# A change to a kernel

A Trainium2 kernel in Tile for eight cores. Each change is traced through the code before it is run; then its result is given, and at the end why.

## The inputs

From the reference program:

~~~python
D_MODEL = 1024
BATCH = 1
SEQ = 1024
DEPTH = 1
D_MIX = D_MODEL
D_SSM = D_MIX // 2
SSM_GROUP = 16
N_SSM_GROUPS = D_SSM // SSM_GROUP
SSM_STATE = 64
N_DIR = 2
D_FOURIER = D_MIX - D_SSM
N_FOURIER_HEADS = 4
FOURIER_HEAD_DIM = D_FOURIER // N_FOURIER_HEADS
D_FF = 2816
CONV_WIDTH = 3
RMS_EPS = 1e-6
DT_MIN = 1e-3
DT_MAX = 1e-1
kernel_name = "hymba_style_s5_fnet_convffn_encoder"
_drawn_inputs = setup_float32
def setup_float32(seed: int = 0) -> dict:
    key = jax.random.key(0)
    ks = jax.random.split(key, 24)
    f32 = jnp.float32
    G, P, H = N_SSM_GROUPS, SSM_STATE, SSM_GROUP
    def nrm(k, shape, scale):
        return jax.random.normal(k, shape, f32) * scale
    x = jax.random.normal(ks[0], (BATCH, SEQ, D_MODEL), f32)
    g_mix = 1.0 + nrm(ks[1], (DEPTH, D_MODEL), 0.02)
    w_in = nrm(ks[2], (DEPTH, D_MODEL, D_MIX), D_MODEL ** -0.5)
    ssm_lam_re = -0.5 * jnp.exp(nrm(ks[3], (DEPTH, N_DIR, G, P), 0.05))
    n_idx = jnp.arange(P, dtype=f32)
    ssm_lam_im = math.pi * n_idx + nrm(ks[4], (DEPTH, N_DIR, G, P), 0.01)
    ssm_log_dt = jax.random.uniform(ks[5], (DEPTH, N_DIR, G), f32,
                                    math.log(DT_MIN), math.log(DT_MAX))
    b_scale = (2.0 * H) ** -0.5
    ssm_b_re = nrm(ks[6], (DEPTH, N_DIR, G, P, H), b_scale)
    ssm_b_im = nrm(ks[7], (DEPTH, N_DIR, G, P, H), b_scale)
    c_scale = P ** -0.5
    ssm_c_re = nrm(ks[8], (DEPTH, N_DIR, G, H, P), c_scale)
    ssm_c_im = nrm(ks[9], (DEPTH, N_DIR, G, H, P), c_scale)
    ssm_d = nrm(ks[10], (DEPTH, D_SSM), 1.0)
    w_glu = nrm(ks[11], (DEPTH, D_SSM, D_SSM), D_SSM ** -0.5)
    b_glu = nrm(ks[12], (DEPTH, D_SSM), 0.02)
    w_fourier = nrm(ks[13], (DEPTH, N_FOURIER_HEADS, FOURIER_HEAD_DIM, FOURIER_HEAD_DIM),
                    FOURIER_HEAD_DIM ** -0.5)
    w_out = nrm(ks[14], (DEPTH, D_MIX, D_MODEL), D_MIX ** -0.5)
    g_ffn = 1.0 + nrm(ks[15], (DEPTH, D_MODEL), 0.02)
    w_up = nrm(ks[16], (DEPTH, D_MODEL, 2 * D_FF), D_MODEL ** -0.5)
    conv_w = nrm(ks[17], (DEPTH, CONV_WIDTH, 2 * D_FF), CONV_WIDTH ** -0.5)
    conv_b = nrm(ks[18], (DEPTH, 2 * D_FF), 0.02)
    w_down = nrm(ks[19], (DEPTH, D_FF, D_MODEL), D_FF ** -0.5)
    g_final = 1.0 + nrm(ks[20], (D_MODEL,), 0.02)
    return {
        "x": x, "g_mix": g_mix, "w_in": w_in,
        "ssm_lam_re": ssm_lam_re, "ssm_lam_im": ssm_lam_im, "ssm_log_dt": ssm_log_dt,
        "ssm_b_re": ssm_b_re, "ssm_b_im": ssm_b_im, "ssm_c_re": ssm_c_re, "ssm_c_im": ssm_c_im,
        "ssm_d": ssm_d, "w_glu": w_glu, "b_glu": b_glu, "w_fourier": w_fourier,
        "w_out": w_out, "g_ffn": g_ffn, "w_up": w_up, "conv_w": conv_w, "conv_b": conv_b,
        "w_down": w_down, "g_final": g_final,
    }
def setup_float32(seed=0):
    import zlib
    import numpy as np
    out = dict(_drawn_inputs(seed))
    spreads = {}
    factors = {'g_mix': 4.707,
     'ssm_lam_re': 8.0,
     'b_glu': 8.0,
     'g_ffn': 4.033,
     'conv_b': 4.046,
     'g_final': 2.95}
    for name, (base, spread) in spreads.items():
        noise = np.random.default_rng([zlib.crc32(name.encode()), seed]).standard_normal(out[name].shape)
        drawn = base * np.exp(spread * noise) if base else spread * noise
        out[name] = __import__('jax').numpy.asarray(drawn.astype(out[name].dtype))
    for name, factor in factors.items():
        out[name] = (out[name] * factor).astype(out[name].dtype)
    return out
def setup_inputs():
    return {k: jnp.asarray(v).astype(jnp.bfloat16) for k, v in setup_float32(0).items()}
~~~

## The kernel

This version passes the check below. Parts that the changes do not touch are left out, as marked.

~~~python
import math
import ml_dtypes
import numpy as np
import concourse.bass as bass
from concourse import mybir
from concourse.kernels.custom_comms.mesh import (
    tile_mesh_allgather_device,
    tile_mesh_alltoall_device,
)
AF = mybir.ActivationFunctionType
ALU = mybir.AluOpType
BF = mybir.dt.bfloat16
F32 = mybir.dt.float32
ALL = ("core_a", "core_b", "hbm")
GROUPS = [list(range(8))]
TWO_PI = 2.0 * math.pi
NFF = 22
EPS = 1e-6
MAGIC = 12582912.0
TURN = 2.0 * math.pi * (1 - 1e-6)
C_ID, C_CC, C_SC, C_IOTA, C_ALT = 0, 128, 256, 384, 512
C_END = 514
def input_shard_spec():
    return {
        "ssm_lam_re": (None, None, ALL, None),
        "ssm_lam_im": (None, None, ALL, None),
        "ssm_log_dt": (None, None, ALL),
        "ssm_b_re": (None, None, ALL, None, None),
        "ssm_b_im": (None, None, ALL, None, None),
        "ssm_c_re": (None, None, ALL, None, None),
        "ssm_c_im": (None, None, ALL, None, None),
        "ssm_d": (None, ALL),
        "w_fourier": (None, ("core_a", "core_b"), None, "hbm"),
    }
def _constants():
    c = np.zeros((128, C_END), np.float64)
    p = np.arange(128)
# ... lines 38 to 50 left out
    edge[1, :7, 129] = 1
    b = ml_dtypes.bfloat16
    return [np.ascontiguousarray(v).astype(b) for v in (c, cs, edge)]
def kernel(tc, ins, outs):
    nc = tc.nc
    V, S, G, T = nc.vector, nc.scalar, nc.gpsimd, nc.tensor
    out = outs[0]
    c_np, cs_np, ed_np = _constants()
    cst_d = nc.inline_tensor(c_np, "cst")
    cs_d = nc.inline_tensor(cs_np, "cstab")
    ed_d = nc.inline_tensor(ed_np, "edge")
    pid = nc.sync.partition_id()
    x_d = ins["x"]
    with tc.sbuf_pool(name="wp", bufs=1) as wp, tc.psum_pool(name="ps", bufs=8) as pp:
        def ps(shape, dt=F32):
            return pp.tile(shape, dt, tag="b", name="b")
        sp = wp
        def sb(shape, dt, name, pool=None):
            return (pool or sp).tile(shape, dt, name=name, tag=name)
        NE, ND = 4, 3
        wupg = [sb([128, 8, 256], BF, f"wupg{i}", wp) for i in range(NE)]
        wupv = [sb([128, 8, 256], BF, f"wupv{i}", wp) for i in range(NE)]
        wdn = [sb([128, 2, 1024], BF, f"wdn{i}", wp) for i in range(ND)]
        wout = sb([128, 8, 1024], BF, "wout", wp)
        wglu = sb([128, 4, 512], BF, "wglu", wp)
        cst = sb([128, C_END], BF, "cst_sb", wp)
        gfin = sb([128, 1024], BF, "gfin", wp)
        vec = sb([128, 188], F32, "vec", wp)
        bgh = sb([128, 4], F32, "bgh", wp)
        xown = sb([128, 1024], BF, "xown", wp)
        xh = sb([128, 1024], BF, "xh", wp)
        hsel = sb([128, 130], BF, "hsel", wp)
        zz = sb([64, 8, 130], BF, "zz", wp)
        yf = sb([64, 8, 130], BF, "yf", wp)
        rz = sb([64, 8, 130], BF, "rz", wp)
        rf = sb([64, 8, 130], BF, "rf", wp)
        zP = sb([128, 4, 130], BF, "zP", wp)
        fP = sb([128, 4, 130], BF, "fP", wp)
        zg = sb([128, 4, 130], BF, "zg", wp)
        gt = sb([128, 4, 130], BF, "gt", wp)
        ones = sb([128, 128], BF, "ones", wp)
        hT = sb([128, 8, 130], BF, "hT", wp)
        hg = sb([128, 8, 130], BF, "hg", wp)
        hn = sb([128, 8, 130], BF, "hn", wp)
        sq = sb([128, 8, 130], BF, "sq", wp)
        mhalf = sb([128, 8], F32, "mhalf", wp)
        dum = sb([128, 2], F32, "dum", wp)
        ident = cst[:, C_ID : C_ID + 128]
        with tc.sbuf_pool(name="fp", bufs=1) as fp:
            sp = fp
            xr = sb([128, 8, 1024], BF, "xr")
            xT = sb([128, 8, 8, 128], BF, "xT")
            pst = sb([128, 128], BF, "pst")
            ld4 = sb([128, 2], BF, "ld4")
            V.memset(pst[:], 0.0)
            V.memset(dum[:], 0.0)
            S.dma_start(out=ld4[64:68, :], in_=ins["ssm_log_dt"][0].rearrange("d g -> g d"))
            S.dma_start(
                out=pst[0:4, :].rearrange("g (d p) -> g d p", d=2),
                in_=ins["ssm_lam_re"][0].rearrange("d g p -> g d p"),
            )
            S.dma_start(
                out=pst[32:36, :].rearrange("g (d p) -> g d p", d=2),
                in_=ins["ssm_lam_im"][0].rearrange("d g p -> g d p"),
            )
            S.activation(dum[:, 0:1], dum[:, 1:2], AF.Exp)
            nc.sync.dma_start(out=cst[:], in_=cst_d[:, :])
            xv = x_d[0].rearrange("(c j) d -> c j d", j=8)
            for j in range(8):
                nc.sync.dma_start(out=xr[:, j, :], in_=xv[:, j, :])
                if j == 3:
                    win = sb([128, 8, 192], BF, "win")
                    w_in = ins["w_in"][0].rearrange("(k p) c -> p k c", p=128)
                    nc.sync.dma_start(
                        out=win[:, :, 64:192], in_=w_in[:, :, bass.ds((pid // 2) * 128 + 512, 128)]
                    )
                    nc.sync.dma_start(out=win[:, :, 0:64], in_=w_in[:, :, bass.ds(pid * 64, 64)])
            bst = sb([128, 2, 4, 16], BF, "bst")
            for ri, nm in enumerate(("ssm_b_re", "ssm_b_im")):
                for d in range(2):
                    G.dma_start(
                        out=bst[64 * d : 64 * d + 64, ri],
                        in_=ins[nm][0, d].rearrange("g p h -> p g h"),
                    )
            wf = sb([128, 64], BF, "wf")
            G.dma_start(out=wf[:], in_=ins["w_fourier"][0, 0])
            gmx = sb([128, 8], BF, "gmx")
            G.dma_start(out=gmx[:], in_=ins["g_mix"][0].rearrange("(k p) -> p k", p=128))
            cstg = sb([64, 2, 2, 64], BF, "cstg")
            for ri, nm in enumerate(("ssm_c_re", "ssm_c_im")):
                G.dma_start(
                    out=cstg[:, ri], in_=ins[nm][0].rearrange("d g h p -> (g h) d p")
                )
            dcol = sb([128, 4], BF, "dcol")
            for j in range(8):
                G.dma_start(
                    out=dcol[16 * j : 16 * j + 16, :], in_=ins["ssm_d"][0].rearrange("(g h) -> h g", h=16)
                )
            cs = sb([128, 8, 1024], BF, "cs")
            for h in range(2):
                nc.sync.dma_start(out=cs[:, 4 * h : 4 * h + 4], in_=cs_d[:, 4 * h : 4 * h + 4, :])
            nc.sync.dma_start(out=wglu[:], in_=ins["w_glu"][0].rearrange("(k p) c -> p k c", p=128))
            nc.sync.dma_start(out=xown[:], in_=x_d[0, bass.ds(pid * 128, 128), :])
            nc.sync.dma_start(out=wout[:], in_=ins["w_out"][0].rearrange("(k p) c -> p k c", p=128))
            wu = ins["w_up"][0].rearrange("(k p) c -> p k c", p=128)
            wd = ins["w_down"][0].rearrange("(t p) c -> p t c", p=128)
            def load_up(i):
                nc.sync.dma_start(out=wupg[i][:], in_=wu[:, :, 256 * i : 256 * i + 256])
                nc.sync.dma_start(
                    out=wupv[i][:], in_=wu[:, :, 2816 + 256 * i : 2816 + 256 * i + 256]
                )
            def load_dn(i):
                nc.sync.dma_start(out=wdn[i][:], in_=wd[:, 2 * i : 2 * i + 2, :])
            for i in range(NE):
                load_up(i)
                if i < ND:
                    load_dn(i)
            V.memset(ones[:], 1.0)
            V.memset(zz[:, 0, 0:1], 0.0)
            V.memset(zz[:, 7, 129:130], 0.0)
            V.memset(yf[:, 0, 0:1], 0.0)
            V.memset(yf[:, 7, 129:130], 0.0)
            V.memset(mhalf[:], -0.5)
            X = sb([128, 2, 4, 128], BF, "X")
            V.memset(X[0:64, :, :, 0:1], 0.0)
            V.memset(X[64:128, :, :, 127:128], 0.0)
            bpad = sb([128, 2, 4, 240], BF, "bpad")
            CW = sb([128, 2, 4, 17, 16], BF, "CW")
            G.memset(bpad[:], 0.0)
            G.memset(CW[0:64, :, :, 0:8, :], 0.0)
            G.memset(CW[64:128, :, :, 9:17, :], 0.0)
            vA = sb([128, 128], BF, "vA")
            vB = sb([128, 128], BF, "vB")
            cw_rows = ins["conv_w"][0].rearrange("k (t p) -> (k t) p", p=128)
            V.memset(xh[:], 0.0)
            V.memset(hsel[:], 0.0)
            pid_g = G.partition_id()
            NQ = 9
            BLt = {}
            def params():
                V.tensor_copy(
                    pst[64:68, :].rearrange("g (d p) -> g d p", d=2),
                    ld4[64:68, :].unsqueeze(2).to_broadcast([4, 2, 64]),
                )
                pps = ps([128, 128], BF)
                T.transpose(pps[:], pst[:], ident)
                prm = sb([128, 3, 4], F32, "prm")
                V.tensor_copy(prm[:], pps[:, 0:96].rearrange("p (k c) -> p k c", k=3)[:, :, 0:4])
# ... lines 199 to 251 left out
                BSH = [128, 2, 4, 16]
# ... lines 253 to 261 left out
                BL = sb([128, 2, 4, 128], BF, "BL")
                m1 = sb([128, 2, 4, 144], F32, "m1")
                m2 = sb([128, 2, 4, 144], F32, "m2")
                SH = [128, 4, 8, 16]
                def bc_b(ri):
                    return bb[:, ri].unsqueeze(2).to_broadcast(SH)
                def bc_p(ri):
                    return pwb[:, ri].rearrange("p j g -> p g j").unsqueeze(3).to_broadcast(SH)
                def v4(m):
                    return m[:, :, 0:128].rearrange("p g (j h) -> p g j h", h=16)
                G.tensor_mul(v4(m2[:, 0]), bc_b(1), bc_p(1))
# ... lines 273 to 283 left out
                BT = sb([128, 2, 4, 128], BF, "BT")
# ... lines 285 to 302 left out
                cc = sb([128, 2, 4, 16], F32, "cc")
                V.tensor_copy(cc[:].rearrange("p r g h -> p r (g h)"), c_ps[:])
                CO = sb([128, 2, 4, 8, 16], BF, "CO")
                SQ = [128, 4, NQ, 16]
                def bc_c(ri):
                    return cc[:, ri].unsqueeze(2).to_broadcast(SQ)
                def bc_q(ri):
                    return pw[:, ri].rearrange("p q g -> p g q").unsqueeze(3).to_broadcast(SQ)
                def v9(m):
                    return m.rearrange("p g (j h) -> p g j h", h=16)
                G.tensor_mul(v9(m2[:, 0]), bc_c(1), bc_q(1))
# ... lines 314 to 330 left out
            def weights():
# ... lines 332 to 334 left out
                AB = sb([128, 128], BF, "AB")
# ... lines 336 to 358 left out
            gp, gw = params(), weights()
            def adv(g, n=1):
                for _ in range(n):
                    next(g, None)
            def x_tile(j):
                tp = ps([128, 8, 128], BF)
                for k in range(8):
                    T.transpose(tp[:, k, :], xr[:, j, 128 * k : 128 * k + 128], ident)
                S.activation(sq[:].rearrange("p a b -> p (a b)")[:, 0:1024], xr[:, j, :], AF.Square, accum_out=ss[:, j : j + 1])
                V.tensor_copy(xT[:, j], tp[:])
            def rstd(h):
                s_ = slice(4 * h, 4 * h + 4)
                V.tensor_scalar(rinv[:, s_], ss[:, s_], 1.0 / 1024, EPS, ALU.mult, ALU.add)
                G.tensor_tensor(rinv[:, s_], rinv[:, s_], mhalf[:, 0:4], ALU.pow)
# ... lines 373 to 393 left out
            adv(gw)
            x_tile(7)
            rstd(1)
            utok = sb([128, 4, 8, 16], BF, "utok")
            pq = sb([128, 8, 128], BF, "pq")
            for jp in range(4):
                pj = ps([128, 2, 192])
                for jj in range(2):
                    for k in range(8):
# ... lines 403 to 406 left out
                V.tensor_mul(
                    utok[:, :, 2 * jp : 2 * jp + 2, :].rearrange("c g j h -> c j g h"),
                    pj[:, :, 0:64].rearrange("c j (g h) -> c j g h", h=16),
                    rinv[:, 2 * jp : 2 * jp + 2].unsqueeze(2).unsqueeze(3).to_broadcast([128, 2, 4, 16]),
# ... lines 411 to 415 left out
            for g in range(4):
                T.transpose(u_ps[:, g, :], utok[:, g].rearrange("c j h -> c (j h)"), ident)
            U = sb([128, 4, 128], BF, "U")
            V.tensor_copy(U[:], u_ps[:])
            adv(gp, 10)
            BT, rt, rdec, CO = (BLt[n] for n in ("BT", "rt", "rdec", "CO"))
            e_ps = [ps([128, 4, 128]) for _ in range(2)]
            E = sb([128, 2, 4, 128], BF, "E")
            for ri in range(2):
                for g in range(4):
                    T.matmul(e_ps[ri][0:64, g, :], BT[:, ri, g, 0:64], U[:, g, :], start=True, stop=True)
                    T.matmul(e_ps[ri][64:128, g, :], BT[:, ri, g, 64:128], U[:, g, ::-1], start=True, stop=True)
                S.copy(E[:, ri], e_ps[ri][:])
            k_ps = ps([128, 4, 128])
            for g in range(4):
                n = 0
                for j in range(8):
                    for ri in range(2):
                        T.matmul(
                            k_ps[:, g, :],
                            bpad[:, ri, g, 112 - 16 * j : 240 - 16 * j],
                            CW[:, ri, g, 8 - j : 16 - j, :].rearrange("p q h -> p (q h)"),
                            start=n == 0,
                            stop=n == 15,
# ... lines 440 to 452 left out
            Z = sb([128, 2, 4, 128], BF, "Z")
            def scan(ri):
                V.tensor_tensor_scan(
                    Z[:, ri].rearrange("p g c -> p (g c)"),
                    rdec[:].rearrange("p g c -> p (g c)"),
                    zin[:, ri].rearrange("p g c -> p (g c)"),
                    0.0,
                    ALU.mult,
                    ALU.add,
                )
# ... lines 463 to 478 left out
            KM = sb([128, 4, 128], BF, "KM")
# ... lines 480 to 531 left out
            V.tensor_copy(yf[:, 1:8, 0:1], yf[:, 0:7, 128:129])
            V.tensor_copy(yf[:, 0:7, 129:130], yf[:, 1:8, 1:2])
            tile_mesh_alltoall_device(tc, rf[:], yf[:], replica_groups=GROUPS)
            G.dma_start(out=vA[:], in_=cw_rows[0:128, :])
            G.dma_start(out=vB[0:4, :], in_=cw_rows[128:132, :])
            G.dma_start(out=vB[4:48, :], in_=ins["conv_b"][0].rearrange("(t p) -> t p", p=128))
            G.dma_start(out=vB[48:56, :], in_=ins["g_ffn"][0].rearrange("(t p) -> t p", p=128))
            G.dma_start(out=vB[56:60, :], in_=ins["b_glu"][0].rearrange("(t p) -> t p", p=128))
            G.dma_start(out=gfin[:], in_=ins["g_final"].rearrange("(o d) -> o d", o=1).to_broadcast([128, 1024]))
            G.dma_start(out=xh[0:1, :], in_=x_d[0, bass.ds((pid_g * 128 + 1023) % 1024, 1), :])
            G.dma_start(out=xh[1:2, :], in_=x_d[0, bass.ds((pid_g * 128 + 128) % 1024, 1), :])
            G.dma_start(out=hsel[0:2, :].unsqueeze(1), in_=ed_d[:, bass.ds(pid_g, 1), :])
            vps = ps([128, 256], BF)
            T.transpose(vps[:, 0:128], vA[:], ident)
            T.transpose(vps[:, 128:188], vB[0:60, :], cst[0:60, C_ID : C_ID + 60])
            V.tensor_copy(vec[:], vps[:, 0:188])
            S.mul(bgh[:], vec[:, 184:188], 0.5)
        lp_cm = tc.sbuf_pool(name="lp", bufs=1, reuse_waits="tile")
        with lp_cm as lp:
            for i in range(11):
                if i >= NE:
                    wupg.append(sb([128, 8, 256], BF, f"wupg{i}", lp))
                    wupv.append(sb([128, 8, 256], BF, f"wupv{i}", lp))
                    load_up(i)
                if i >= ND:
                    wdn.append(sb([128, 2, 1024], BF, f"wdn{i}", lp))
                    load_dn(i)
            hb = [ps([128, 3, 130]) for _ in range(3)]
            def hps(m):
                return hb[m // 3][:, m % 3, :]
            for m in range(8):
                T.matmul(
                    hps(m), xh[:, 128 * m : 128 * m + 128], hsel[:], start=m % 3 == 0, stop=False,
                    skip_group_check=True,
                )
                T.matmul(
                    hps(m)[:, 1:129], xown[:, 128 * m : 128 * m + 128], ident, start=False, stop=False,
                    skip_group_check=True,
                )
            rzv = rz[:].rearrange("p (i two) f -> p two i f", two=2)
# ... lines 572 to 580 left out
            for k in range(4):
                for m in range(8):
                    T.matmul(
                        hps(m), wout[:, k, 128 * m : 128 * m + 128], zg[:, k, :], start=False, stop=False,
                        skip_group_check=True,
                    )
            V.tensor_copy(fP[0:64], rfv[:, 0])
            V.tensor_copy(fP[64:128], rfv[:, 1])
            for m in range(8):
                for k in range(4):
                    T.matmul(
                        hps(m), wout[:, 4 + k, 128 * m : 128 * m + 128], fP[:, k, :], start=False, stop=k == 3,
                        skip_group_check=True,
                    )
                S.activation(sq[:, m, :], hps(m), AF.Square)
                V.tensor_copy(hT[:, m, :], hps(m))
                V.tensor_scalar_mul(hg[:, m, :], hps(m), vec[:, 176 + m : 177 + m])
            s_ps = ps([128, 2])
            rh = sb([128, 2], F32, "rh", wp)
            V.memset(rh[:], 1.0)
            for m in range(8):
                T.matmul(s_ps[:, 0:1], sq[:, m, 0:128], ones[:, 0:1], start=m == 0, stop=m == 7)
            for m in range(8):
                T.matmul(s_ps[0:2, 1:2], sq[:, m, 128:130], ones[:, 0:1], start=m == 0, stop=m == 7)
            V.tensor_scalar(rh[:, 0:1], s_ps[:, 0:1], 1.0 / 1024, EPS, ALU.mult, ALU.add)
            V.tensor_scalar(rh[0:2, 1:2], s_ps[0:2, 1:2], 1.0 / 1024, EPS, ALU.mult, ALU.add)
            G.tensor_tensor(rh[:], rh[:], mhalf[:, 0:2], ALU.pow)
            dgh = sb([128, 130], BF, "dgh", wp)
            V.tensor_scalar_mul(dgh[:, 0:128], ident, rh[:, 0:1])
            V.tensor_scalar_mul(dgh[0:2, 128:130], cst[0:2, C_ID : C_ID + 2], rh[0:2, 1:2])
            rbh = ps([128, 130])
            T.matmul(rbh[:, 0:128], ones[:], dgh[:, 0:128], start=True, stop=True)
            T.matmul(rbh[:, 128:130], ones[0:2, :], dgh[0:2, 128:130], start=True, stop=True)
            for m in range(8):
                V.tensor_mul(hn[:, m, :], hg[:, m, :], rbh[:])
            op = wp
            o_ps = [ps([128, 512]) for _ in range(2)]
            for h in range(2):
                for m in range(4):
                    T.matmul(
                        o_ps[h][:, 128 * m : 128 * m + 128], hT[:, 4 * h + m, 1:129], ident, start=m == 0, stop=False,
                        skip_group_check=True,
                    )
            with tc.sbuf_pool(name="op", bufs=1) as op:
                for i in range(NFF):
                    u_p = ps([128, 2, 130])
                    for b, w in enumerate((wupg, wupv)):
                        for k in range(8):
                            T.matmul(
                                u_p[:, b, :], w[i // 2][:, k, 128 * (i % 2) : 128 * (i % 2) + 128], hn[:, k, :],
                                start=k == 0, stop=k == 7,
                            )
                    cv = op.tile([128, 2, 128], F32, tag="cv", name="cv", bufs=3)
                    ga = op.tile([128, 128], F32, tag="ga", name="ga", bufs=3)
                    hh = op.tile([128, 128], BF, tag="hh", name="hh", bufs=3)
                    for b in range(2):
                        t = i + 22 * b
                        S.activation(
                            cv[:, b, :], u_p[:, b, 1:129], AF.Identity,
                            bias=vec[:, 132 + t : 133 + t], scale=vec[:, 44 + t : 45 + t],
                        )
                        V.scalar_tensor_tensor(
                            cv[:, b, :], u_p[:, b, 0:128], vec[:, t : t + 1], cv[:, b, :], ALU.mult, ALU.add
                        )
                        V.scalar_tensor_tensor(
                            cv[:, b, :], u_p[:, b, 2:130], vec[:, 88 + t : 89 + t], cv[:, b, :], ALU.mult, ALU.add
                        )
                    S.activation(ga[:], cv[:, 0, :], AF.Gelu_apprx_tanh)
                    V.tensor_mul(hh[:], ga[:], cv[:, 1, :])
                    for h in range(2):
                        T.matmul(
                            o_ps[h][:], hh[:], wdn[i // 2][:, i % 2, 512 * h : 512 * h + 512], start=False,
                            stop=i == NFF - 1, skip_group_check=True,
                        )
                fs = op.tile([128, 2], F32, name="fs")
                for h in range(2):
                    jf = op.tile([128, 512], BF, tag="jf", name="jf", bufs=2)
                    S.activation(jf[:], o_ps[h][:], AF.Square, accum_out=fs[:, h : h + 1])
                fr = op.tile([128, 1], F32, name="fr")
                V.tensor_add(fr[:], fs[:, 0:1], fs[:, 1:2])
                V.tensor_scalar(fr[:], fr[:], 1.0 / 1024, EPS, ALU.mult, ALU.add)
                G.tensor_tensor(fr[:], fr[:], mhalf[:, 0:1], ALU.pow)
                of = op.tile([128, 1024], BF, name="of")
                for h in range(2):
                    V.scalar_tensor_tensor(
                        of[:, 512 * h : 512 * h + 512], o_ps[h][:], fr[:], gfin[:, 512 * h : 512 * h + 512],
                        ALU.mult, ALU.mult,
                    )
                ga_ = op.tile([128, 8, 1024], BF, name="gath")
                tile_mesh_allgather_device(tc, ga_[:], of[:], "R p f -> S p R f", replica_groups=GROUPS)
                nc.sync.dma_start(out=out[0].rearrange("(r p) d -> p r d", p=128), in_=ga_[:])
~~~

## The check

Each version is built for the chip and then run in the instruction-level simulator with its race detector on. The run must end, and the outputs must be finite and agree with the reference within bounds. A version can fail by a data race, a semaphore race, a deadlock, NaN or inf, wrong values, a read of memory that it has not written, or a refusal by the build. The simulator fills memory that was never written with NaN and refuses most reads of bytes that still belong to an earlier tile. Tile gives a tile its slot at its first write; tiles of one tag take their slots in the order in which the code first writes them, while other ready work may be reordered; a deadlock over slots is found when the kernel is built.

## Change 1, to the kernel above

~~~diff
--- before.py
+++ after.py
@@ -3,10 +3,9 @@
 import numpy as np
 import concourse.bass as bass
 from concourse import mybir
-from concourse.kernels.custom_comms.mesh import (
-    tile_mesh_allgather_device,
-    tile_mesh_alltoall_device,
-)
+from concourse.kernels.custom_comms.mesh import tile_mesh_alltoall_device
+from concourse.libnrt import get_dma_mask_from_physical
+from concourse.replica_groups import PhysicalAddress, logical_to_physical_core_id
 AF = mybir.ActivationFunctionType
 ALU = mybir.AluOpType
 BF = mybir.dt.bfloat16
@@ -14,7 +13,8 @@
 ALL = ("core_a", "core_b", "hbm")
 GROUPS = [list(range(8))]
 TWO_PI = 2.0 * math.pi
-NFF = 22
+NFF = 11
+NOWN = 3
 EPS = 1e-6
 MAGIC = 12582912.0
 TURN = 2.0 * math.pi * (1 - 1e-6)
@@ -51,6 +51,10 @@
     edge[1, :7, 129] = 1
     b = ml_dtypes.bfloat16
     return [np.ascontiguousarray(v).astype(b) for v in (c, cs, edge)]
+def _route(arm, rank):
+    base = arm.logical - arm.logical % 8
+    dst = logical_to_physical_core_id(base + rank)
+    return PhysicalAddress.from_phys(dst), get_dma_mask_from_physical(arm.pa.phys, dst)
 def kernel(tc, ins, outs):
     nc = tc.nc
     V, S, G, T = nc.vector, nc.scalar, nc.gpsimd, nc.tensor
@@ -67,15 +71,12 @@
         sp = wp
         def sb(shape, dt, name, pool=None):
             return (pool or sp).tile(shape, dt, name=name, tag=name)
-        NE, ND = 4, 3
-        wupg = [sb([128, 8, 256], BF, f"wupg{i}", wp) for i in range(NE)]
-        wupv = [sb([128, 8, 256], BF, f"wupv{i}", wp) for i in range(NE)]
-        wdn = [sb([128, 2, 1024], BF, f"wdn{i}", wp) for i in range(ND)]
+        wup = [sb([128, 2, 1408], BF, f"wup{k}", wp) for k in range(8)]
         wout = sb([128, 8, 1024], BF, "wout", wp)
         wglu = sb([128, 4, 512], BF, "wglu", wp)
         cst = sb([128, C_END], BF, "cst_sb", wp)
         gfin = sb([128, 1024], BF, "gfin", wp)
-        vec = sb([128, 188], F32, "vec", wp)
+        vec = sb([128, 100], F32, "vec", wp)
         bgh = sb([128, 4], F32, "bgh", wp)
         xown = sb([128, 1024], BF, "xown", wp)
         xh = sb([128, 1024], BF, "xh", wp)
@@ -92,6 +93,7 @@
         hT = sb([128, 8, 130], BF, "hT", wp)
         hg = sb([128, 8, 130], BF, "hg", wp)
         hn = sb([128, 8, 130], BF, "hn", wp)
+        hp = sb([128, 8, 130], BF, "hp", wp)
         sq = sb([128, 8, 130], BF, "sq", wp)
         mhalf = sb([128, 8], F32, "mhalf", wp)
         dum = sb([128, 2], F32, "dum", wp)
@@ -115,16 +117,13 @@
             )
             S.activation(dum[:, 0:1], dum[:, 1:2], AF.Exp)
             nc.sync.dma_start(out=cst[:], in_=cst_d[:, :])
-            xv = x_d[0].rearrange("(c j) d -> c j d", j=8)
-            for j in range(8):
-                nc.sync.dma_start(out=xr[:, j, :], in_=xv[:, j, :])
-                if j == 3:
-                    win = sb([128, 8, 192], BF, "win")
-                    w_in = ins["w_in"][0].rearrange("(k p) c -> p k c", p=128)
-                    nc.sync.dma_start(
-                        out=win[:, :, 64:192], in_=w_in[:, :, bass.ds((pid // 2) * 128 + 512, 128)]
-                    )
-                    nc.sync.dma_start(out=win[:, :, 0:64], in_=w_in[:, :, bass.ds(pid * 64, 64)])
+            win = sb([128, 8, 192], BF, "win")
+            w_in = ins["w_in"][0].rearrange("(k p) c -> p k c", p=128)
+            wf = sb([128, 64], BF, "wf")
+            gmx = sb([128, 8], BF, "gmx")
+            G.dma_start(out=wf[:], in_=ins["w_fourier"][0, 0])
+            nc.sync.dma_start(out=win[:, :, 64:192], in_=w_in[:, :, bass.ds((pid // 2) * 128 + 512, 128)])
+            G.dma_start(out=gmx[:], in_=ins["g_mix"][0].rearrange("(k p) -> p k", p=128))
             bst = sb([128, 2, 4, 16], BF, "bst")
             for ri, nm in enumerate(("ssm_b_re", "ssm_b_im")):
                 for d in range(2):
@@ -132,39 +131,51 @@
                         out=bst[64 * d : 64 * d + 64, ri],
                         in_=ins[nm][0, d].rearrange("g p h -> p g h"),
                     )
-            wf = sb([128, 64], BF, "wf")
-            G.dma_start(out=wf[:], in_=ins["w_fourier"][0, 0])
-            gmx = sb([128, 8], BF, "gmx")
-            G.dma_start(out=gmx[:], in_=ins["g_mix"][0].rearrange("(k p) -> p k", p=128))
             cstg = sb([64, 2, 2, 64], BF, "cstg")
             for ri, nm in enumerate(("ssm_c_re", "ssm_c_im")):
-                G.dma_start(
+                S.dma_start(
                     out=cstg[:, ri], in_=ins[nm][0].rearrange("d g h p -> (g h) d p")
                 )
+            xv = x_d[0].rearrange("(c j) d -> c j d", j=8)
+            for j in range(8):
+                nc.sync.dma_start(out=xr[:, j, :], in_=xv[:, j, :])
+                if j == 1:
+                    nc.sync.dma_start(out=win[:, :, 0:64], in_=w_in[:, :, bass.ds(pid * 64, 64)])
             dcol = sb([128, 4], BF, "dcol")
-            for j in range(8):
-                G.dma_start(
-                    out=dcol[16 * j : 16 * j + 16, :], in_=ins["ssm_d"][0].rearrange("(g h) -> h g", h=16)
-                )
+            dc1 = sb([16, 4], BF, "dc1")
+            G.dma_start(out=dc1[:], in_=ins["ssm_d"][0].rearrange("(g h) -> h g", h=16))
             cs = sb([128, 8, 1024], BF, "cs")
             for h in range(2):
                 nc.sync.dma_start(out=cs[:, 4 * h : 4 * h + 4], in_=cs_d[:, 4 * h : 4 * h + 4, :])
+            vB = sb([128, 128], BF, "vB")
+            half = pid % 2
+            cw_rows = ins["conv_w"][0].flatten_outer_dims() if False else ins["conv_w"][0].rearrange("k c -> (k c)")
+            cw_rows = cw_rows.rearrange("(q s t p) -> s q t p", s=2, t=11, p=128)
+            cb_rows = ins["conv_b"][0].rearrange("(q s t p) -> s q t p", s=2, t=11, p=128)
+            for q in range(6):
+                nc.sync.dma_start(out=vB[11 * q : 11 * q + 11, :].unsqueeze(0), in_=cw_rows[bass.ds(half, 1), q])
+            for q in range(2):
+                nc.sync.dma_start(
+                    out=vB[66 + 11 * q : 77 + 11 * q, :].unsqueeze(0), in_=cb_rows[bass.ds(half, 1), q]
+                )
+            nc.sync.dma_start(out=vB[88:96, :], in_=ins["g_ffn"][0].rearrange("(t p) -> t p", p=128))
+            nc.sync.dma_start(out=vB[96:100, :], in_=ins["b_glu"][0].rearrange("(t p) -> t p", p=128))
+            V.memset(xh[:], 0.0)
+            V.memset(hsel[:], 0.0)
+            nc.sync.dma_start(out=xh[0:1, :], in_=x_d[0, bass.ds((pid * 128 + 1023) % 1024, 1), :])
+            nc.sync.dma_start(out=xh[1:2, :], in_=x_d[0, bass.ds((pid * 128 + 128) % 1024, 1), :])
+            nc.sync.dma_start(out=hsel[0:2, :].unsqueeze(1), in_=ed_d[:, bass.ds(pid, 1), :])
+            nc.sync.dma_start(out=xown[:], in_=x_d[0, bass.ds(pid * 128, 128), :])
             nc.sync.dma_start(out=wglu[:], in_=ins["w_glu"][0].rearrange("(k p) c -> p k c", p=128))
-            nc.sync.dma_start(out=xown[:], in_=x_d[0, bass.ds(pid * 128, 128), :])
-            nc.sync.dma_start(out=wout[:], in_=ins["w_out"][0].rearrange("(k p) c -> p k c", p=128))
-            wu = ins["w_up"][0].rearrange("(k p) c -> p k c", p=128)
-            wd = ins["w_down"][0].rearrange("(t p) c -> p t c", p=128)
-            def load_up(i):
-                nc.sync.dma_start(out=wupg[i][:], in_=wu[:, :, 256 * i : 256 * i + 256])
-                nc.sync.dma_start(
-                    out=wupv[i][:], in_=wu[:, :, 2816 + 256 * i : 2816 + 256 * i + 256]
-                )
-            def load_dn(i):
-                nc.sync.dma_start(out=wdn[i][:], in_=wd[:, 2 * i : 2 * i + 2, :])
-            for i in range(NE):
-                load_up(i)
-                if i < ND:
-                    load_dn(i)
+            wo = ins["w_out"][0].rearrange("(k p) c -> p k c", p=128)
+            for h in range(4):
+                nc.sync.dma_start(out=wout[:, 2 * h : 2 * h + 2], in_=wo[:, 2 * h : 2 * h + 2])
+            nc.sync.dma_start(out=gfin[:], in_=ins["g_final"].rearrange("(o d) -> o d", o=1).to_broadcast([128, 1024]))
+            wu = ins["w_up"][0].rearrange("(k p) (b s c) -> s k p b c", p=128, b=2, s=2)
+            wd = ins["w_down"][0].rearrange("(s t p) c -> s t p c", s=2, p=128)
+            for k in range(8):
+                for b in range(2):
+                    nc.sync.dma_start(out=wup[k][:, b, :].unsqueeze(0), in_=wu[bass.ds(half, 1), k, :, b, :])
             V.memset(ones[:], 1.0)
             V.memset(zz[:, 0, 0:1], 0.0)
             V.memset(zz[:, 7, 129:130], 0.0)
@@ -176,15 +187,9 @@
             V.memset(X[64:128, :, :, 127:128], 0.0)
             bpad = sb([128, 2, 4, 240], BF, "bpad")
             CW = sb([128, 2, 4, 17, 16], BF, "CW")
-            G.memset(bpad[:], 0.0)
-            G.memset(CW[0:64, :, :, 0:8, :], 0.0)
-            G.memset(CW[64:128, :, :, 9:17, :], 0.0)
-            vA = sb([128, 128], BF, "vA")
-            vB = sb([128, 128], BF, "vB")
-            cw_rows = ins["conv_w"][0].rearrange("k (t p) -> (k t) p", p=128)
-            V.memset(xh[:], 0.0)
-            V.memset(hsel[:], 0.0)
-            pid_g = G.partition_id()
+            V.memset(bpad[:], 0.0)
+            V.memset(CW[0:64, :, :, 0:8, :], 0.0)
+            V.memset(CW[64:128, :, :, 9:17, :], 0.0)
             NQ = 9
             BLt = {}
             def params():
@@ -394,7 +399,7 @@
             adv(gw)
             x_tile(7)
             rstd(1)
-            utok = sb([128, 4, 8, 16], BF, "utok")
+            utok = gt[:].rearrange("p a b -> p (a b)")[:, 0:512].rearrange("p (g j h) -> p g j h", g=4, j=8)
             pq = sb([128, 8, 128], BF, "pq")
             for jp in range(4):
                 pj = ps([128, 2, 192])
@@ -426,6 +431,11 @@
                     T.matmul(e_ps[ri][0:64, g, :], BT[:, ri, g, 0:64], U[:, g, :], start=True, stop=True)
                     T.matmul(e_ps[ri][64:128, g, :], BT[:, ri, g, 64:128], U[:, g, ::-1], start=True, stop=True)
                 S.copy(E[:, ri], e_ps[ri][:])
+            dsl = zP[0:16, 0, 0:128].rearrange("p (j h) -> p j h", h=16)
+            V.tensor_copy(dsl, cst[0:16, C_ID : C_ID + 16].unsqueeze(1).to_broadcast([16, 8, 16]))
+            d_ps = ps([128, 4])
+            T.matmul(d_ps[:], zP[0:16, 0, 0:128], dc1[:], start=True, stop=True)
+            V.tensor_copy(dcol[:], d_ps[:])
             k_ps = ps([128, 4, 128])
             for g in range(4):
                 n = 0
@@ -532,30 +542,16 @@
             V.tensor_copy(yf[:, 1:8, 0:1], yf[:, 0:7, 128:129])
             V.tensor_copy(yf[:, 0:7, 129:130], yf[:, 1:8, 1:2])
             tile_mesh_alltoall_device(tc, rf[:], yf[:], replica_groups=GROUPS)
-            G.dma_start(out=vA[:], in_=cw_rows[0:128, :])
-            G.dma_start(out=vB[0:4, :], in_=cw_rows[128:132, :])
-            G.dma_start(out=vB[4:48, :], in_=ins["conv_b"][0].rearrange("(t p) -> t p", p=128))
-            G.dma_start(out=vB[48:56, :], in_=ins["g_ffn"][0].rearrange("(t p) -> t p", p=128))
-            G.dma_start(out=vB[56:60, :], in_=ins["b_glu"][0].rearrange("(t p) -> t p", p=128))
-            G.dma_start(out=gfin[:], in_=ins["g_final"].rearrange("(o d) -> o d", o=1).to_broadcast([128, 1024]))
-            G.dma_start(out=xh[0:1, :], in_=x_d[0, bass.ds((pid_g * 128 + 1023) % 1024, 1), :])
-            G.dma_start(out=xh[1:2, :], in_=x_d[0, bass.ds((pid_g * 128 + 128) % 1024, 1), :])
-            G.dma_start(out=hsel[0:2, :].unsqueeze(1), in_=ed_d[:, bass.ds(pid_g, 1), :])
-            vps = ps([128, 256], BF)
-            T.transpose(vps[:, 0:128], vA[:], ident)
-            T.transpose(vps[:, 128:188], vB[0:60, :], cst[0:60, C_ID : C_ID + 60])
-            V.tensor_copy(vec[:], vps[:, 0:188])
-            S.mul(bgh[:], vec[:, 184:188], 0.5)
-        lp_cm = tc.sbuf_pool(name="lp", bufs=1, reuse_waits="tile")
-        with lp_cm as lp:
-            for i in range(11):
-                if i >= NE:
-                    wupg.append(sb([128, 8, 256], BF, f"wupg{i}", lp))
-                    wupv.append(sb([128, 8, 256], BF, f"wupv{i}", lp))
-                    load_up(i)
-                if i >= ND:
-                    wdn.append(sb([128, 2, 1024], BF, f"wdn{i}", lp))
-                    load_dn(i)
+            vps = ps([128, 100], BF)
+            T.transpose(vps[:], vB[0:100, :], cst[0:100, C_ID : C_ID + 100])
+            V.tensor_copy(vec[:], vps[:])
+            S.mul(bgh[:], vec[:, 96:100], 0.5)
+        with tc.sbuf_pool(name="lp", bufs=1, reuse_waits="tile") as lp:
+            wdn = []
+            for t in range(NFF):
+                wdn.append(sb([128, 1024], BF, f"wdn{t}", lp))
+                nc.sync.dma_start(out=wdn[t][:].unsqueeze(0), in_=wd[bass.ds(half, 1), t])
+            gath = sb([128, 8, 1024], BF, "gath", lp)
             hb = [ps([128, 3, 130]) for _ in range(3)]
             def hps(m):
                 return hb[m // 3][:, m % 3, :]
@@ -594,7 +590,7 @@
                     )
                 S.activation(sq[:, m, :], hps(m), AF.Square)
                 V.tensor_copy(hT[:, m, :], hps(m))
-                V.tensor_scalar_mul(hg[:, m, :], hps(m), vec[:, 176 + m : 177 + m])
+                V.tensor_scalar_mul(hg[:, m, :], hps(m), vec[:, 88 + m : 89 + m])
             s_ps = ps([128, 2])
             rh = sb([128, 2], F32, "rh", wp)
             V.memset(rh[:], 1.0)
@@ -613,59 +609,106 @@
             T.matmul(rbh[:, 128:130], ones[0:2, :], dgh[0:2, 128:130], start=True, stop=True)
             for m in range(8):
                 V.tensor_mul(hn[:, m, :], hg[:, m, :], rbh[:])
-            op = wp
-            o_ps = [ps([128, 512]) for _ in range(2)]
+            def to_peer(cc, dst, src):
+                for arm in tc.SwitchCoreId([mybir.EngineType.Pool], n=128):
+                    pa, mask = _route(arm, (arm.logical % 8) ^ 1)
+                    cc.remote_dma(
+                        dst, src, remote_sem=cc.sems[0], pid=pa.pnc, routing_id=pa.rid, dma_engine_mask=mask
+                    )
+                cc.wait_inc(cc.sems[0], 16, acquire=[dst])
+            with tc.collective(
+                replica_groups=GROUPS, shared_outs=[hp[:]], sems=1, alternate_barrier_sems=True
+            ) as cc:
+                to_peer(cc, hp[:], hn[:])
+            op = lp
+            o_ps = [ps([128, 512]) for _ in range(4)]
             for h in range(2):
                 for m in range(4):
                     T.matmul(
-                        o_ps[h][:, 128 * m : 128 * m + 128], hT[:, 4 * h + m, 1:129], ident, start=m == 0, stop=False,
+                        o_ps[h][:, 128 * m : 128 * m + 128], hT[:, 4 * h + m, 1:129], ident,
+                        start=m == 0, stop=False, skip_group_check=True,
+                    )
+            ps_out = sb([128, 1024], BF, "ps_out", lp)
+            ps_in = sb([128, 1024], BF, "ps_in", lp)
+            def ffn(i, src, acc, first, last):
+                u_p = ps([128, 2, 130])
+                for b in range(2):
+                    for k in range(8):
+                        T.matmul(
+                            u_p[:, b, :], wup[k][:, b, 128 * i : 128 * i + 128], src[:, k, :],
+                            start=k == 0, stop=k == 7,
+                        )
+                cv = op.tile([128, 2, 128], F32, tag="cv", name="cv", bufs=3)
+                ga = op.tile([128, 128], F32, tag="ga", name="ga", bufs=3)
+                hh = op.tile([128, 128], BF, tag="hh", name="hh", bufs=3)
+                for b in range(2):
+                    t = i + 11 * b
+                    S.activation(
+                        cv[:, b, :], u_p[:, b, 1:129], AF.Identity,
+                        bias=vec[:, 66 + t : 67 + t], scale=vec[:, 22 + t : 23 + t],
+                    )
+                    V.scalar_tensor_tensor(
+                        cv[:, b, :], u_p[:, b, 0:128], vec[:, t : t + 1], cv[:, b, :], ALU.mult, ALU.add
+                    )
+                    V.scalar_tensor_tensor(
+                        cv[:, b, :], u_p[:, b, 2:130], vec[:, 44 + t : 45 + t], cv[:, b, :], ALU.mult, ALU.add
+                    )
+                S.activation(ga[:], cv[:, 0, :], AF.Gelu_apprx_tanh)
+                V.tensor_mul(hh[:], ga[:], cv[:, 1, :])
+                for h in range(2):
+                    T.matmul(
+                        acc[h][:], hh[:], wdn[i][:, 512 * h : 512 * h + 512], start=first, stop=last,
                         skip_group_check=True,
                     )
-            with tc.sbuf_pool(name="op", bufs=1) as op:
-                for i in range(NFF):
-                    u_p = ps([128, 2, 130])
-                    for b, w in enumerate((wupg, wupv)):
-                        for k in range(8):
-                            T.matmul(
-                                u_p[:, b, :], w[i // 2][:, k, 128 * (i % 2) : 128 * (i % 2) + 128], hn[:, k, :],
-                                start=k == 0, stop=k == 7,
-                            )
-                    cv = op.tile([128, 2, 128], F32, tag="cv", name="cv", bufs=3)
-                    ga = op.tile([128, 128], F32, tag="ga", name="ga", bufs=3)
-                    hh = op.tile([128, 128], BF, tag="hh", name="hh", bufs=3)
-                    for b in range(2):
-                        t = i + 22 * b
-                        S.activation(
-                            cv[:, b, :], u_p[:, b, 1:129], AF.Identity,
-                            bias=vec[:, 132 + t : 133 + t], scale=vec[:, 44 + t : 45 + t],
-                        )
-                        V.scalar_tensor_tensor(
-                            cv[:, b, :], u_p[:, b, 0:128], vec[:, t : t + 1], cv[:, b, :], ALU.mult, ALU.add
-                        )
-                        V.scalar_tensor_tensor(
-                            cv[:, b, :], u_p[:, b, 2:130], vec[:, 88 + t : 89 + t], cv[:, b, :], ALU.mult, ALU.add
-                        )
-                    S.activation(ga[:], cv[:, 0, :], AF.Gelu_apprx_tanh)
-                    V.tensor_mul(hh[:], ga[:], cv[:, 1, :])
+            for i in range(NOWN):
+                ffn(i, hn, o_ps[0:2], False, False)
+            for i in range(NFF):
+                ffn(i, hp, o_ps[2:4], i == 0, i == NFF - 1)
+            S.copy(ps_out[:, 0:512], o_ps[2][:])
+            V.tensor_copy(ps_out[:, 512:1024], o_ps[3][:])
+            with tc.collective(
+                replica_groups=GROUPS, shared_outs=[ps_in[:]], sems=1, alternate_barrier_sems=True
+            ) as cc:
+                to_peer(cc, ps_in[:], ps_out[:])
+            for i in range(NOWN, NFF):
+                if i == NFF - 1:
                     for h in range(2):
                         T.matmul(
-                            o_ps[h][:], hh[:], wdn[i // 2][:, i % 2, 512 * h : 512 * h + 512], start=False,
-                            stop=i == NFF - 1, skip_group_check=True,
+                            o_ps[h][:], ident, ps_in[:, 512 * h : 512 * h + 512], start=False, stop=False,
+                            skip_group_check=True,
                         )
-                fs = op.tile([128, 2], F32, name="fs")
-                for h in range(2):
-                    jf = op.tile([128, 512], BF, tag="jf", name="jf", bufs=2)
-                    S.activation(jf[:], o_ps[h][:], AF.Square, accum_out=fs[:, h : h + 1])
-                fr = op.tile([128, 1], F32, name="fr")
-                V.tensor_add(fr[:], fs[:, 0:1], fs[:, 1:2])
-                V.tensor_scalar(fr[:], fr[:], 1.0 / 1024, EPS, ALU.mult, ALU.add)
-                G.tensor_tensor(fr[:], fr[:], mhalf[:, 0:1], ALU.pow)
-                of = op.tile([128, 1024], BF, name="of")
-                for h in range(2):
-                    V.scalar_tensor_tensor(
-                        of[:, 512 * h : 512 * h + 512], o_ps[h][:], fr[:], gfin[:, 512 * h : 512 * h + 512],
-                        ALU.mult, ALU.mult,
-                    )
-                ga_ = op.tile([128, 8, 1024], BF, name="gath")
-                tile_mesh_allgather_device(tc, ga_[:], of[:], "R p f -> S p R f", replica_groups=GROUPS)
-                nc.sync.dma_start(out=out[0].rearrange("(r p) d -> p r d", p=128), in_=ga_[:])
+                ffn(i, hn, o_ps[0:2], False, i == NFF - 1)
+            fs = op.tile([128, 2], F32, name="fs")
+            jf = op.tile([128, 1024], BF, name="jf")
+            og = op.tile([128, 1024], F32, name="og")
+            S.activation(jf[:, 0:512], o_ps[0][:], AF.Square, accum_out=fs[:, 0:1])
+            S.activation(jf[:, 512:1024], o_ps[1][:], AF.Square, accum_out=fs[:, 1:2])
+            for h in range(2):
+                V.tensor_mul(og[:, 512 * h : 512 * h + 512], o_ps[h][:], gfin[:, 512 * h : 512 * h + 512])
+            fr = op.tile([128, 1], F32, name="fr")
+            V.tensor_add(fr[:], fs[:, 0:1], fs[:, 1:2])
+            V.tensor_scalar(fr[:], fr[:], 1.0 / 1024, EPS, ALU.mult, ALU.add)
+            G.tensor_tensor(fr[:], fr[:], mhalf[:, 0:1], ALU.pow)
+            of = op.tile([128, 1024], BF, name="of")
+            V.tensor_scalar_mul(of[:, 0:512], og[:, 0:512], fr[:])
+            S.mul(of[:, 512:1024], og[:, 512:1024], fr[:])
+            with tc.collective(
+                replica_groups=GROUPS, shared_outs=[gath[:]], sems=1, alternate_barrier_sems=True
+            ) as cc:
+                for arm in tc.SwitchCoreId([mybir.EngineType.Pool], n=128):
+                    r = arm.logical % 8
+                    if r:
+                        pa, mask = _route(arm, 0)
+                        cc.remote_dma(
+                            gath[:, r, :], of[:], remote_sem=cc.sems[0], pid=pa.pnc, routing_id=pa.rid,
+                            dma_engine_mask=mask,
+                        )
+                    else:
+                        cc.wait_entry_barrier(synchronizes=[gath[:]])
+                        n = sum(bin(get_dma_mask_from_physical(
+                            logical_to_physical_core_id(arm.logical + q), arm.pa.phys)).count("1") for q in range(1, 8))
+                        cc.wait_inc(cc.sems[0], n, acquire=[gath[:]])
+            nc.sync.dma_start(out=out[0, 0:128, :], in_=of[:])
+            nc.sync.dma_start(
+                out=out[0, 128:1024, :].rearrange("(r p) d -> p r d", p=128), in_=gath[:, 1:8, :]
+            )
~~~

### Trace

1. Hunks in order.
- Imports and `_route`: physical addressing and a DMA-engine mask per destination.
- `NFF = 11`, `NOWN = 3`: each core holds half of the feed-forward columns.
- `wup` (eight tiles) replaces `wupg`, `wupv` and the early `wdn`. `vec` shrinks to 100 columns and `hp` is added.
- Input loads are reordered. `win`, `wf` and `gmx` move up, `dcol` is built from `dc1`, and `vB` is loaded early by halves.
- `xh`, `hsel` and `gfin` loads move to the sync queue; the memsets of `bpad` and `CW` move from GpSimd to VectorE.
- `utok` becomes a view of `gt`; `zP` is scratch for a replication matmul into `d_ps`.
- The late vector loads go; one transpose builds `vec`.
- Pool `lp` holds eleven `wdn` tiles, `gath` and the `op` tiles.
- `hn` is exchanged with the neighbouring core, `ffn` runs on `hn` and `hp`, and partial sums are exchanged through `ps_out` and `ps_in`.
- The all-gather becomes a send to rank 0, followed by two output DMAs.

2. Space. The early weights were 8·4096 + 3·4096 = 45056 bytes per partition; `wup` is 8·5632 = 45056. `hp` adds 2080, `vec` loses 352, and `vA` and the separate `utok` lose 256 and 1024. `lp` loses seven pairs of up tiles at 4096 each and gains `gath` at 16384, which the old `op` pool also held. Growth is small, and the total cannot be formed because `params` and `weights` are partly left out.

3. Do the half-column loads agree with the columns used? `"(k p) (b s c) -> s k p b c"` gives c = 5632/4 = 1408 = 11·128. `ffn` slices `128 * i` for i = 0, 5, 10, ending at 1408. The taps use q = 0..5 as (k, b), so `vec` columns 0..21, 22..43 and 44..65 are the three taps. Bias is 66..87, `g_ffn` 88..95 and `b_glu` 96..99. For i = 10, b = 1, t = 21 and the bias column is 87. Indices close.

4. Can `unsqueeze(0)` on an SBUF destination misplace rows? `wup[k][:, b, :].unsqueeze(0)` puts a size-1 dim before the partitions. The Trainium skill's DMA page warns that partition steps in a non-leading dim mis-address. It says nothing of a leading dim of count 1, which may be dropped before lowering. This remains a modest risk, shared by `vB`, `wup` and `wdn`.

5. `dcol`: `dsl` holds sixteen identity columns repeated eight times, so `T.matmul(d_ps[:], zP[0:16, 0, 0:128], dc1[:], ...)` gives row p the value `dc1[p % 16]`, what the eight DMAs placed. K is 16 on both operands. `zP` is scratch before its later use, and Tile orders that. Lines that read `dcol` are left out.

6. `utok`: `gt` has 4·130 = 520 elements; the view takes 512 as 4·8·16. The `gt` tile is tracked, so later writers wait for the transposes. `vB[0:100]` is completely written: 66 + 22 + 8 + 4 = 100.

7. PSUM slots. `o_ps` is four tiles, but `o_ps[2]` and `o_ps[3]` get slots at the first peer `ffn`, after four `u_p` tiles have been written. First writes run o0, o1, u0, u1, u2, u3, o2, o3, u4. Four accumulators leave four of eight slots for `u_p`, each freed once its convolution reads end. No cycle appears.

8. Accumulation. `o_ps[0]` opens with `start=m == 0`, whose cleared bits cover its bank; later columns overwrite. `o_ps[2]` opens at i == 0 over all 512 columns. At i = 10 the identity matmul adds `ps_in` before the last `ffn`. Peer-sum order: peer trips 0..10 finish, the copies fill `ps_out`, the exchange runs, and own trips 3..10 follow. Residual `hT` enters once, on the owner. Arithmetic holds.

9. Exchange waits. `(arm.logical % 8) ^ 1` pairs 0 with 1, up to 6 with 7. Every core sends and waits with `cc.wait_inc(cc.sems[0], 16, acquire=[dst])`. Is 16 consistent with the mask count used in the gather? It is if the pair's mask has sixteen bits; the mask function is unprinted. No unmatched count can be shown.

10. The end operands: `S.mul(of[:, 512:1024], og[:, 512:1024], fr[:])` takes a per-partition scale, which ScalarE allows as an SBUF pointer. The two engines reading `o_ps[0]` are serialised by Tile within a bank.

11. Who writes `gath`? In the arm with r = 3, the core sends `of` to rank 0's `gath[:, 3, :]` and has no `cc.wait_inc`. For r = 7 it sends slot 7. For r = 0 it waits for the sum over q = 1..7, so slots 1..7 arrive before the acquire is satisfied. Slot 0 is unwritten there, but the final DMA reads `gath[:, 1:8, :]`, so core 0 is covered.

12. What do cores 1 to 7 do next? The last two DMAs stand outside the switch: `out[0, 128:1024, :]` is filled from `gath[:, 1:8, :]` on every core. `_route(arm, 0)` names rank 0 as the only destination, and no local instruction writes `gath`. On core 3 the bytes of `gath` therefore have no writer under that name. `lp` follows `fp`, so the bytes hold a closed tile's data or nothing. `out[0, 0:128, :]` on core 3 also receives core 3's tokens instead of rows 0..127. The old `tile_mesh_allgather_device` filled all eight slots on every core.

13. Could only core 0's result count? The printed check does not limit it, and even then the read on cores 1 to 7 executes. Whether `shared_outs` makes those bytes count as owned on a core that receives nothing is not printed. This is the uncertainty that keeps a pass possible.

14. Weighing. The sums, slots and halves close; the size-1 leading dim and the mask count are unproved risks. The unconditional read of `gath` on seven cores happens on every schedule and has no writer there. Forecast: the simulator most likely stops at that read of bytes never written as `gath`. If the read is tolerated and only core 0 is compared, the version passes.

Verdict before the run: it reads memory that it has not written, or goes out of bounds (chance of passing: 45 in 100).

### Result

The version was refused by the build.

~~~text
ValueError: I-179: neuron-cc cannot compile the DMA traced at kernel.py:177. Its destination access pattern on vB_178 is [[1, 1], [88, 16], [1, 88]] ([step, count] in elements, after Bass reshaped it to match the other side), starting at element 0. Dim 0 has a step of 1, but dim 0 on SB visits partitions, which are 128 elements apart in this tensor. To stay inside one partition, make that partition dim 0 with a count of 1 and put the steps in later dims, for example tile[p : p + 1, :].rearrange("o (a b) -> o a b", b=...). To visit several partitions, step a multiple of 128 elements, or issue one DMA for each step of dim 0.
~~~

## Why change 1 failed

Another version passed the same check. Against the failing version:

~~~diff
--- before.py
+++ after.py
@@ -153,10 +153,11 @@
             cw_rows = cw_rows.rearrange("(q s t p) -> s q t p", s=2, t=11, p=128)
             cb_rows = ins["conv_b"][0].rearrange("(q s t p) -> s q t p", s=2, t=11, p=128)
             for q in range(6):
-                nc.sync.dma_start(out=vB[11 * q : 11 * q + 11, :].unsqueeze(0), in_=cw_rows[bass.ds(half, 1), q])
+                nc.sync.dma_start(out=vB[11 * q : 11 * q + 11, :], in_=cw_rows[bass.ds(half, 1), q].rearrange("s t p -> (s t) p"))
             for q in range(2):
                 nc.sync.dma_start(
-                    out=vB[66 + 11 * q : 77 + 11 * q, :].unsqueeze(0), in_=cb_rows[bass.ds(half, 1), q]
+                    out=vB[66 + 11 * q : 77 + 11 * q, :],
+                    in_=cb_rows[bass.ds(half, 1), q].rearrange("s t p -> (s t) p"),
                 )
             nc.sync.dma_start(out=vB[88:96, :], in_=ins["g_ffn"][0].rearrange("(t p) -> t p", p=128))
             nc.sync.dma_start(out=vB[96:100, :], in_=ins["b_glu"][0].rearrange("(t p) -> t p", p=128))
@@ -175,7 +176,7 @@
             wd = ins["w_down"][0].rearrange("(s t p) c -> s t p c", s=2, p=128)
             for k in range(8):
                 for b in range(2):
-                    nc.sync.dma_start(out=wup[k][:, b, :].unsqueeze(0), in_=wu[bass.ds(half, 1), k, :, b, :])
+                    nc.sync.dma_start(out=wup[k][:, b, :], in_=wu[bass.ds(half, 1), k, :, b, :].rearrange("s p c -> (s p) c"))
             V.memset(ones[:], 1.0)
             V.memset(zz[:, 0, 0:1], 0.0)
             V.memset(zz[:, 7, 129:130], 0.0)
@@ -550,7 +551,7 @@
             wdn = []
             for t in range(NFF):
                 wdn.append(sb([128, 1024], BF, f"wdn{t}", lp))
-                nc.sync.dma_start(out=wdn[t][:].unsqueeze(0), in_=wd[bass.ds(half, 1), t])
+                nc.sync.dma_start(out=wdn[t][:], in_=wd[bass.ds(half, 1), t].rearrange("s p c -> (s p) c"))
             gath = sb([128, 8, 1024], BF, "gath", lp)
             hb = [ps([128, 3, 130]) for _ in range(3)]
             def hps(m):
@@ -620,6 +621,8 @@
                 replica_groups=GROUPS, shared_outs=[hp[:]], sems=1, alternate_barrier_sems=True
             ) as cc:
                 to_peer(cc, hp[:], hn[:])
+            for q in range(1, 8):
+                G.memset(gath[:, q, :], 0.0)
             op = lp
             o_ps = [ps([128, 512]) for _ in range(4)]
             for h in range(2):
~~~

The build refuses the first `vB` load: `out=vB[11 * q : 11 * q + 11, :].unsqueeze(0)` at q = 0. `unsqueeze(0)` puts a dim of count 1 before the partitions, so `[11, 128]` becomes `[1, 11, 128]`. The source, `cw_rows[bass.ds(half, 1), q]`, is 11 · 128 = 1408 contiguous elements, and 1408 = 16 · 88. Bass reshaped the destination to match, giving the message's `[[1, 1], [88, 16], [1, 88]]` from element 0.

The rule, from the message: dim 0 of an SBUF pattern visits partitions, which are 128 elements apart in `vB`. Here dim 0 has step 1 and count 1, while a later dim steps 88, so eleven rows would have to be reached through later dims. The Trainium skill's DMA page gives the reason: partitions come from dim 0 only, and later steps stay inside that partition's row.

The repair drops `unsqueeze(0)` and folds the size-1 dim on the DRAM side: `.rearrange("s t p -> (s t) p")` for `vB`, and `"s p c -> (s p) c"` for `wup` and `wdn`. Dim 0 is then the partitions, so this cures the pattern. The message names only the `vB` load; whether the `wup` and `wdn` loads would also have been refused is not run.

On a chip. The build refuses this version, so no program exists and nothing reaches a chip.

The trace in hindsight. Step 4 reached the right lines and let them go. It said that a leading dim of count 1 "may be dropped before lowering" and called it a modest risk. The page row it cited already covers the case: after `unsqueeze(0)` the partition dim is a non-leading dim, and it steps whole partitions. The source was also contiguous, 1408 elements, so a reshape of both sides could be foreseen. Compare `hsel[0:2, :].unsqueeze(1)`, which keeps the partitions first.

Steps 11 to 13 suspected a second fault, the read of `gath[:, 1:8, :]` on cores 1 to 7. The passing version adds `G.memset(gath[:, q, :], 0.0)` for q = 1 to 7, which gives those slots a writer. What that read does without it is not run: step 14 forecast a stop at that read in the simulator, but the build refused the version before any read could happen.

Step 9 says every core waits at `cc.wait_inc`, and step 11 says the same of core 0. By default it only declares the count, and this core's later accesses of the buffers in `acquire=` wait. Step 2 left out that the late `wdn` tiles go from 8 · 4096 = 32768 bytes to 11 · 2048 = 22528 for all eleven.

To carry over. When a DMA's SBUF destination gets `unsqueeze(0)` to match a size-1 dim left by a `bass.ds(..., 1)` slice of the source, check that dim 0 of the destination still steps the partitions.
